# A change to a kernel

A Trainium2 kernel in raw Bass. Each change is traced through the code before it is run; then its result is given, and at the end why.

## The inputs

From the reference program:

~~~python
D_MODEL = 2048
BATCH = 1
SEQ = 256
DEPTH = 2
HEAD_DIM = 128
FOX_HEADS = 8
DSA_HEADS = 8
IDX_HEADS = 16
IDX_DIM = 64
IDX_TOPK_MAX = 256
SWA_HEADS = 32
SWA_KV_HEADS = 4
SWA_HEAD_DIM = 64
SWA_WINDOW = 128
Q_BLOCK = 128
DSA_Q_BLOCK = 64
ROPE_THETA = 10000.0
EPS = 1e-6
NEG = -1e30
FOX_W = FOX_HEADS * HEAD_DIM
DSA_W = DSA_HEADS * HEAD_DIM
SWA_W = SWA_HEADS * SWA_HEAD_DIM
SWA_KV_W = SWA_KV_HEADS * SWA_HEAD_DIM
EVEN_SPLITS = [FOX_W, FOX_W, FOX_W, FOX_W, FOX_HEADS,
               DSA_W, DSA_W, DSA_W, DSA_W,
               IDX_HEADS * IDX_DIM, IDX_DIM, IDX_HEADS]
EVEN_IN = sum(EVEN_SPLITS)
ODD_SPLITS = [SWA_W, SWA_KV_W, SWA_KV_W, SWA_W]
ODD_IN = sum(ODD_SPLITS)
N_EVEN = (DEPTH + 1) // 2
N_ODD = DEPTH // 2
kernel_name = "hybrid_fox_dsa_swa_gated"
_drawn_inputs = setup_inputs
def setup_inputs(seed: int = 0) -> dict:
    key = jax.random.key(seed)
    ks = jax.random.split(key, 13)
    nrm = lambda k, shape, s: jax.random.normal(k, shape, jnp.float32) * s
    gain = lambda k, shape: 1.0 + 0.02 * jax.random.normal(k, shape, jnp.float32)
    return {
        "x": nrm(ks[0], (BATCH, SEQ, D_MODEL), 1.0),
        "norm_even": gain(ks[1], (N_EVEN, D_MODEL)),
        "w_in_even": nrm(ks[2], (N_EVEN, D_MODEL, EVEN_IN), D_MODEL ** -0.5),
        "b_f_even": nrm(ks[3], (N_EVEN, FOX_HEADS), 0.1),
        "g_qk_fox": gain(ks[4], (N_EVEN, 2, HEAD_DIM)),
        "g_qk_dsa": gain(ks[5], (N_EVEN, 2, HEAD_DIM)),
        "g_kidx": gain(ks[6], (N_EVEN, IDX_DIM)),
        "w_out_even": nrm(ks[7], (N_EVEN, FOX_W + DSA_W, D_MODEL), (FOX_W + DSA_W) ** -0.5),
        "norm_odd": gain(ks[8], (N_ODD, D_MODEL)),
        "w_in_odd": nrm(ks[9], (N_ODD, D_MODEL, ODD_IN), D_MODEL ** -0.5),
        "g_qk_swa": gain(ks[10], (N_ODD, 2, SWA_HEAD_DIM)),
        "sinks": nrm(ks[11], (N_ODD, SWA_HEADS), 0.5),
        "w_out_odd": nrm(ks[12], (N_ODD, SWA_W, D_MODEL), SWA_W ** -0.5),
    }
def setup_inputs(seed=0):
    import zlib
    import numpy as np
    out = dict(_drawn_inputs(seed))
    spreads = {}
    factors = {'norm_even': 3.835,
     'b_f_even': 4.288,
     'g_qk_fox': 8.0,
     'g_qk_dsa': 8.0,
     'g_kidx': 6.165,
     'norm_odd': 8.0,
     'g_qk_swa': 8.0,
     'sinks': 33.726}
    for name, (base, spread) in spreads.items():
        noise = np.random.default_rng([zlib.crc32(name.encode()), seed]).standard_normal(out[name].shape)
        drawn = base * np.exp(spread * noise) if base else spread * noise
        out[name] = __import__('jax').numpy.asarray(drawn.astype(out[name].dtype))
    for name, factor in factors.items():
        out[name] = (out[name] * factor).astype(out[name].dtype)
    return out
~~~

## The kernel

This version passes the check below. Parts that the changes do not touch are left out, as marked.

~~~python
from contextlib import ExitStack
import concourse.bass as bass
from concourse import mybir
F32 = mybir.dt.float32
F32R = mybir.dt.float32r
ALU = mybir.AluOpType
ACT = mybir.ActivationFunctionType
AX = mybir.AxisListType
P = 128
T = 2
CW = 512
# ... lines 12 to 17 stand in the diff
SCORES_AT = [1, 4, 7, 10]
FLIP_AT = [3, 6, 9, 12]
PV_AT = [4, 7, 10, 13]
YFLIP_AT = [6, 9, 12, 15]
class Steps:
    def __init__(self, eng, sem):
        self.eng, self.sem, self.n, self.base = eng, sem, 0, 0
    def did(self, instruction):
        instruction.then_inc(self.sem, 1)
        self.n += 1
    def settle(self):
        self.eng.wait_ge(self.sem, self.base + self.n)
    def enter(self, turn, per_turn):
        self.base, self.start, self.per = turn * per_turn, self.n, per_turn
    def leave(self, turns):
        assert self.n - self.start == self.per, (self.sem, self.n - self.start)
        self.n, self.base = self.start + self.per * turns, 0
def hybrid_trunk(nc, x, norm_even, w_in_even, b_f_even, g_qk_fox, g_qk_dsa, g_kidx, w_out_even,
                 norm_odd, w_in_odd, g_qk_swa, sinks, w_out_odd, rope, out):
    D = x.shape[2]
    KT = D // P
    OC = D // CW
    V = KT // VK
# ... lines 41 to 43 left out
    SH, SKV, SD = 32, 4, 64
# ... lines 45 to 53 left out
    GROUP0 = 3
    OUT0 = GROUP0 + 16
    KV = OUT0 + OC
    SWA0 = KV + 1
    OUT1 = SWA0 + 8
    NCH = OUT1 + OC
    OUT_ORDER = ([(0, s) for s in range(6)] + [(1, s) for s in range(6)] + [(0, 6), (0, 7), (1, 6), (1, 7)]
                 + [(c, s) for c in (2, 3) for s in range(8)])
    ctx = ExitStack()
    with ctx:
        def sb(name, shape, dt=F32):
            return ctx.enter_context(nc.sbuf_tensor(name, shape, dt))
        def sem(name):
            return ctx.enter_context(nc.semaphore(name))
# ... lines 68 to 73 left out
        bias = sb("bias", [P, 12, 3 * P])
# ... lines 75 to 78 left out
        sq = sb("sq", [P, T, CW])
        tmp = sb("tmp", [P, T, CW])
        vals = sb("vals", [P, T, CW])
        gate = sb("gate", [P, T, CW])
        qT, kT = sb("qT", [P, 4, T * P]), sb("kT", [P, 4, T * P])
# ... lines 84 to 88 left out
        norms = sb("norms", [P, 2 * KT])
        small = sb("small", [P, 360])
        col = iter(range(0, 360))
        def cols(n):
            a = [next(col) for _ in range(n)][0]
            return small[:, a:a + n]
        one_c = cols(1)
        ssq = cols(8).rearrange("p (t c) -> p t c", t=T)
        ssum = cols(T)
        var, lnv, r0, na, nb, rinv = (cols(16) for _ in range(6))
        rstd, nrstd = cols(T), cols(T)
        negmax = cols(8).rearrange("p (b a t) -> p b a t", b=2, a=2)
# ... lines 101 to 106 stand in the diff
        bf_b = cols(H0)
        zf, nzf, azf, mzf, ezf, lzf, logf = (cols(T * H0).rearrange("p (t h) -> p t h", t=T) for _ in range(7))
        cq = cols(T * H0).rearrange("p (t h) -> p t h", t=T)
        top8 = cols(8)
        ssumq = cols(16)
        spare = cols(1)
        tri = ysb[:, :, :, :].rearrange("p b t n -> p (b t n)")[:, 0:2 * P]
        norm_rows = qT[0:2 * KT, 0, 0:P]
        rope_sb = kT[:, :, :].rearrange("p h n -> p (h n)")[:, 0:T * (HD + SD)].rearrange("p (t n) -> p t n", t=T)
# ... lines 116 to 122 left out
        lf_b = [vals[:, :, :].rearrange("p t (h n) -> p t h n", h=4), gate[:, :, :].rearrange("p t (h n) -> p t h n", h=4)]
        ps_proj = [ctx.enter_context(nc.psum_tensor(f"ps_proj{i}", [P, CW], F32)) for i in range(4)]
        ps_s = ctx.enter_context(nc.psum_tensor("ps_s", [P, CW], F32))
        ps_t = ctx.enter_context(nc.psum_tensor("ps_t", [P, CW], F32))
# ... lines 127 to 133 stand in the diff
        hi_ready, lo_ready, visit_done = sem("hi_ready"), sem("lo_ready"), sem("visit_done")
        chunk_read = sem("chunk_read")
        out_added = sem("out_added")
        consts_ready = sem("consts_ready")
        tables_ready = sem("tables_ready")
        norms_flipped, norms_ready = sem("norms_flipped"), sem("norms_ready")
        x_flipped, xhi_ready, xlo_ready = sem("x_flipped"), sem("xhi_ready"), sem("xlo_ready")
        squares_ready = sem("squares_ready")
        var_ready, root_ready = sem("var_ready"), sem("root_ready")
        rstd_ready = sem("rstd_ready")
        qk_read, qk_normed, qk_swapped, qk_ready = sem("qk_read"), sem("qk_normed"), sem("qk_swapped"), sem("qk_ready")
        qk_flipped, qkT_ready = sem("qk_flipped"), sem("qkT_ready")
        vals_ready, sig_ready, gate_ready = sem("vals_ready"), sem("sig_ready"), sem("gate_ready")
        scores_done, max_ready, prob_ready = sem("scores_done"), sem("max_ready"), sem("prob_ready")
        prob_flipped, probT_ready = sem("prob_flipped"), sem("probT_ready")
        pv_done, y_ready, y_flipped, yhi_ready, ylo_ready = (
            sem("pv_done"), sem("y_ready"), sem("y_flipped"), sem("yhi_ready"), sem("ylo_ready"))
        kv_picked, sinks_picked = sem("kv_picked"), sem("sinks_picked")
        ix_swapped, ix_roped, ix_flipped, ixT_ready = sem("ix_swapped"), sem("ix_roped"), sem("ix_flipped"), sem("ixT_ready")
        ik_swapped, ik_read = sem("ik_swapped"), sem("ik_read")
        logits_done, relu_ready, weighed = sem("logits_done"), sem("relu_ready"), sem("weighed")
        gate_abs, gate_soft, logf_ready, lfb_ready = sem("gate_abs"), sem("gate_soft"), sem("logf_ready"), sem("lfb_ready")
        cq_done, cq_ready, ck_done, ck_read = sem("cq_done"), sem("cq_ready"), sem("ck_done"), sem("ck_read")
        dve_did, act_did, pool_did = sem("dve_did"), sem("act_did"), sem("pool_did")
        w0 = w_in_even[0].rearrange("(k p) n -> p k n", p=P)
        w1 = w_in_odd[0].rearrange("(k p) n -> p k n", p=P)
        wo0 = w_out_even[0].rearrange("(k p) n -> p k n", p=P)
        wo1 = w_out_odd[0].rearrange("(k p) n -> p k n", p=P)
# ... lines 162 to 168 stand in the diff
            turns = 2 * c + s // RAW
            if isinstance(c, int) and c < GROUP0:
                return 16 * (turns + 1) + (16 * (turns - 3) if c == 2 else 0)
            return 16 * (turns + 1) + 32
        def event_of(kind, k=0):
            return {"rstd0": 0, "ik": 1, "even": 2 + k, "rstd1": 10, "kv": 11, "odd": 12 + k}[kind]
# ... lines 175 to 181 stand in the diff
                return sp.dma_start(w_raw[:, s % RAW, :, at:at + width],
                                    src[:, k:k + VK, bass.ds(first_col, width)]).then_inc(w_landed[s % RAW], 16)
            def ring_free(c, s):
                if not isinstance(c, int) or V * c + s >= RAW:
# ... lines 186 to 191 stand in the diff
                        weights(c, s, w0, AF, H0, at=IW)
            with sp.Fori(0, 2) as kind:
                with sp.Fori(0, 2) as half:
                    with sp.Fori(0, 4) as part:
                        for s in range(V):
                            c = kind * 8 + half * 4 + part + GROUP0
                            ring_free(c, s)
                            weights(c, s, w0, kind * DSA + half * CW + part * FW)
            sp.wait_ge(weighed, 9 + 9)
            for c in range(OC):
                sp.dma_start(resid[:, :, c * CW:(c + 1) * CW], x_dram[:, :, c * CW:(c + 1) * CW]).then_inc(resid_landed, 16)
            for v, (c, s) in enumerate(OUT_ORDER):
# ... lines 204 to 217 left out
            for c in range(OC):
                sp.wait_ge(out_added, OC + c + 1)
                sp.dma_start(out_dram[:, :, c * CW:(c + 1) * CW], resid[:, :, c * CW:(c + 1) * CW]).then_inc(out_stored, 16)
            sp.wait_ge(out_stored, 16 * OC)
        @block.tensor
        def _(pe):
            def project(c, s, bank, acts_hi, acts_lo, kt=None, width=CW, first=False, last=False):
                k0 = VK * s if kt is None else kt
                pe.wait_ge(lo_ready, V * c + s + 1)
                for k in range(VK):
                    for t in range(T):
                        o = ps_proj[2 * bank + t][:, 0:width]
                        a_hi = acts_hi[:, k0 + k, t * P:(t + 1) * P]
                        a_lo = acts_lo[:, k0 + k, t * P:(t + 1) * P]
                        h, l = w_hi[:, s % HL, k, 0:width], w_lo[:, s % HL, k, 0:width]
                        nc.tensor.matmul(o, a_hi, h, start=first and k == 0, stop=False)
# ... lines 234 to 249 stand in the diff
                if layer == 0:
                    pe.wait_ge(x_landed[c], 16)
                else:
                    pe.wait_ge(out_added, c + 1)
                if c >= 2:
                    pe.wait_ge(xlo_ready, OC * layer + c - 1)
                for k in range(4):
                    for t in range(T):
                        a = (k % 2) * 2 * P + t * P
                        mm = nc.tensor.transpose(banks[k // 2][:, a:a + P],
                                                 resid[:, t, c * CW + k * P:c * CW + (k + 1) * P], ident[:, :])
                mm.then_inc(x_flipped, 1)
# ... lines 262 to 286 left out
            def flip_prob(n, j, odd):
                pe.wait_ge(prob_ready, n + 1)
                for a in range(2 if odd else 1):
                    bank = (ps_p, ps_s)[a]
# ... lines 291 to 320 left out
            def attention(h, base, group, odd):
# ... lines 322 to 324 left out
                for j in range(4):
                    if h == PV_AT[j]:
                        (pv_odd if odd else pv_even)(base + j, j, group)
                for j in range(4):
                    if h == FLIP_AT[j]:
                        flip_prob(base + j, j, odd)
                for j in range(4):
                    if h == SCORES_AT[j]:
                        (scores_odd if odd else scores_even)(base + j, j, group)
            def output_stage(layer):
# ... lines 335 to 343 stand in the diff
                        pe.wait_ge(ylo_ready, base)
                    if v == 12:
# ... lines 346 to 348 left out
                    if layer == 0 and v == 20:
                        flip_x(1, 0)
                    if layer == 0 and v == 23:
                        flip_x(1, 1)
                    if layer == 0 and v == 29:
                        flip_x(1, 2)
                    project(c0 + v // V, v % V, (c0 + c) % 2, y_hi, y_lo, kt=VK * s, first=s == 0, last=s == 7)
# ... lines 356 to 375 stand in the diff
                        nc.tensor.matmul(ps_o[:, H0:2 * H0], tri[:, P:2 * P], logf[:, 0, :], start=True, stop=False)
                        nc.tensor.matmul(ps_o[:, H0:2 * H0], tri[:, 0:P], logf[:, 1, :], start=False, stop=True)\
                            .then_inc(cq_done, 1)
                    if 5 <= h < 9:
# ... lines 380 to 383 left out
                        bank = (ps_s, ps_t, ps_p, ps_o)[i]
                        for b in range(2):
                            for t in range(T):
                                a = b * 2 * P + t * P
                                mm = nc.tensor.transpose(bank[:, a:a + P], ix[:, t, (2 * i + b) * P:(2 * i + b + 1) * P],
# ... lines 389 to 409 left out
                    if 11 <= h < 19:
# ... lines 411 to 414 left out
                        for a, bank in enumerate((ps_s, ps_p)):
                            r = slice(a * ID, (a + 1) * ID)
                            nc.tensor.matmul(bank[:, 0:P], ixT[r, i, 0:P], ikT[r, 0:P], start=True, stop=True)
                            mm = nc.tensor.matmul(bank[:, P:3 * P], ixT[r, i, P:2 * P], ikT[r, :], start=True, stop=True)
# ... lines 419 to 424 left out
            pe.wait_ge(ck_read, 4)
            with pe.Fori(0, 3) as turn:
# ... lines 427 to 433 stand in the diff
                        if h in (22, 23):
                            flip_qk(turn * 4 + 6 + h - 22, h - 22)
            output_stage(0)
# ... lines 437 to 447 stand in the diff
                        flip_qk(18 + (h - 13) // 2, (h - 13) // 2)
            with pe.Fori(0, 3) as turn:
# ... lines 450 to 456 stand in the diff
            output_stage(1)
        @block.scalar
        def _(act):
            own = Steps(act, act_did)
            def split_hi(c, s, width=CW):
                act.wait_ge(w_landed[s % RAW], landed_count(c, s))
                if not isinstance(c, int) or V * c + s >= HL:
                    act.wait_ge(visit_done, V * c + s - HL + 1)
# ... lines 465 to 474 stand in the diff
                    act.wait_ge(x_landed[c], 16)
                else:
                    act.wait_ge(out_added, c + 1)
                if OC * layer + c:
                    act.wait_ge(squares_ready, OC * layer + c)
                for t in range(T):
                    i = nc.scalar.activation(tmp[:, t, :], resid[:, t, c * CW:(c + 1) * CW], ACT.Square,
                                             accum_out=ssq[:, t, c:c + 1])
                i.then_inc(squares_ready, 1)
                act.wait_ge(x_flipped, OC * layer + c + 1)
# ... lines 485 to 489 left out
            def root(e, n):
# ... lines 491 to 493 left out
                nc.scalar.activation(r0[:, 0:n], lnv[:, 0:n], ACT.Exp, scale=-0.5).then_inc(root_ready, 1)
            def read_index(c):
# ... lines 496 to 498 left out
                width = chunk_width(c)
# ... lines 500 to 502 left out
                i.then_inc(chunk_read, 1)
            def read_qk(c, bank, width, k, settled):
# ... lines 505 to 507 left out
                if settled is not None:
                    act.wait_ge(gate_ready, settled)
                for t in range(T):
                    ps = ps_proj[2 * bank + t][:, 0:width]
                    if width == CW:
                        q_to, s_to = qk[:, t, :], sq[:, t, :]
                    else:
                        q_to, s_to = (b[:, :, :].rearrange("p t n -> p (t n)")[:, t * width:(t + 1) * width] for b in (qk, sq))
                    nc.scalar.activation(q_to, ps, ACT.Copy, scale=rstd[:, t:t + 1])
                    i = nc.scalar.activation(s_to, ps, ACT.Square, scale=rstd[:, t:t + 1])
                i.then_inc(qk_read, 1)
            def copy_marker(to):
                own_i = nc.scalar.activation(lnv[:, 15:16], one_c, ACT.Copy)
                own_i.then_inc(to, 1)
            def read_vals(c, bank, at=0, width=CW):
                act.wait_ge(visit_done, (c + 1) * V)
                for t in range(T):
                    i = nc.scalar.activation(vals[:, t, 0:width], ps_proj[2 * bank + t][:, at:at + width],
                                             ACT.Copy, scale=rstd[:, t:t + 1])
                i.then_inc(vals_ready, 1)
# ... lines 528 to 537 stand in the diff
                nc.scalar.activation(sq[:, :, :], sq[:, :, :], ACT.Exp, scale=-1.0).then_inc(sig_ready, 1)
            def move_qkT(step, half, to):
                act.wait_ge(qk_flipped, step + 1)
                nc.scalar.activation(to[:, 2 * half:2 * half + 2, :].rearrange("p b n -> p (b n)"), ps_t[:, :], ACT.Copy)\
                    .then_inc(qkT_ready, 1)
            def exp_scores(n, j, odd):
                act.wait_ge(max_ready, n + 1)
# ... lines 545 to 555 stand in the diff
                for a in range(2 if odd else 1):
                    i = nc.scalar.activation(probT[:, a, :], (ps_p, ps_s)[a][:, 0:3 * P], ACT.Copy)
                i.then_inc(probT_ready, 1)
            def y_hi_part(n, kt):
                act.wait_ge(y_flipped, n + 1)
                nc.scalar.activation(y_hi[:, kt, :], ps_o[:, 2 * P:4 * P], ACT.Copy).then_inc(yhi_ready, 1)
            def attention(h, base, kt, odd):
# ... lines 563 to 565 left out
                for j in range(4):
                    if h == FLIP_AT[j]:
                        move_probT(base + j, j, odd)
                for j in range(4):
                    if h == SCORES_AT[j]:
                        exp_scores(base + j, j, odd)
# ... lines 572 to 585 stand in the diff
                            if v == at:
                                x_hi_part(1, c)
# ... lines 588 to 595 stand in the diff
                            (flat[:, 4 * HD + ID:4 * HD + ID + 2 * SD],
                             g_qk_swa.rearrange("a b d -> a (b d)")[0].partition_broadcast(P)),
                            (sinks_b, sinks[0].partition_broadcast(P)),
                            (bf_b, b_f_even[0].partition_broadcast(P))):
                act.dma_start(to, src).then_inc(small_landed, 16)
            act.wait_ge(consts_ready, 2)
# ... lines 602 to 608 stand in the diff
            root(event_of("rstd0"), T)
            for c in range(GROUP0):
                for s in range(V):
                    ahead(c, s, chunk_width(c + 1))
                    if c >= 1 and s == 0:
                        read_index(c - 1)
            for part in range(4):
                for s in range(V):
                    h = V * part + s
                    ahead(GROUP0 + part, s)
                    if h == 0:
# ... lines 620 to 624 left out
                        nc.scalar.activation(lzf, ezf, ACT.Ln, bias=one_c).then_inc(gate_soft, 1)
                    if 5 <= h < 9:
                        act.wait_ge(ix_flipped, h - 4)
                        nc.scalar.activation(ixT[:, 2 * (h - 5):2 * (h - 5) + 2, :].rearrange("p b n -> p (b n)"),
                                             (ps_s, ps_t, ps_p, ps_o)[h - 5][:, :], ACT.Copy).then_inc(ixT_ready, 1)
                    if h == 9:
                        act.wait_ge(ix_flipped, 5)
                        nc.scalar.activation(ikT[:, :], ps_t[:, 0:2 * P], ACT.Copy).then_inc(ixT_ready, 1)
# ... lines 633 to 654 left out
                    if h == 3 * V:
                        read_vals(GROUP0 + 2, (GROUP0 + 2) % 2)
                        copy_marker(chunk_read)
            with act.Fori(0, 3) as turn:
                own.enter(turn, 5)
                c0 = turn * 4 + GROUP0 + 4
                for part in range(4):
                    for s in range(V):
                        h = V * part + s
# ... lines 664 to 670 stand in the diff
                            copy_marker(chunk_read)
                        if h == V + 2:
                            root(turn * 2 + event_of("even", 2), 8)
                        if h in (14, 15):
                            move_qkT(turn * 4 + 4 + h - 14, h - 14, qT)
                        if h == 2 * V:
                            read_qk(c0 + 1, (GROUP0 + 1) % 2, CW, turn * 2 + 3, None)
                            copy_marker(chunk_read)
# ... lines 679 to 692 left out
            for part in range(2):
                for s in range(V):
# ... lines 695 to 705 left out
                    if h == V:
                        read_qk(SWA0, 0, CW, 9, None)
                        copy_marker(chunk_read)
                    if h == V + 2:
                        root(event_of("odd", 0), 16)
                    if h in (13, 15):
                        move_qkT(18 + (h - 13) // 2, (h - 13) // 2, qT)
            with act.Fori(0, 3) as turn:
                own.enter(turn, 4)
                c0 = turn * 2 + SWA0 + 2
                for part in range(2):
                    for s in range(V):
                        h = V * part + s
# ... lines 719 to 725 stand in the diff
                        if h == V:
                            read_qk(c0, 0, CW, turn + 10, turn + 5)
                            copy_marker(chunk_read)
                        if h == V + 2:
                            root(turn + event_of("odd", 1), 16)
                        if h in (14, 15):
                            move_qkT(turn * 2 + 20 + h - 14, h - 14, qT)
# ... lines 733 to 735 left out
        def _(dve):
            own = Steps(dve, dve_did)
            v_ = nc.vector
            def split_lo(c, s, width=CW):
                dve.wait_ge(hi_ready, V * c + s + 1)
# ... lines 741 to 750 stand in the diff
                for k in range(4):
                    kt = 4 * c + k
                    i = v_.scalar_tensor_tensor(out=x_lo[:, kt, :], in0=banks[k // 2][:, (k % 2) * 2 * P:(k % 2 + 1) * 2 * P],
                                                scalar=norms[:, KT * layer + kt:KT * layer + kt + 1],
                                                in1=x_hi[:, kt, :], op0=ALU.mult, op1=ALU.subtract)
                i.then_inc(xlo_ready, 1)
            def variance(ss, n, count):
                own.settle()
                v_.tensor_scalar(var[:, 0:n], ss, 1.0 / count, EPS, ALU.mult, ALU.add).then_inc(var_ready, 1)
            def refine(e, n, to):
                dve.wait_ge(var_ready, e + 1)
                dve.wait_ge(root_ready, e + 1)
                own.did(v_.tensor_tensor(na[:, 0:n], r0[:, 0:n], r0[:, 0:n], ALU.mult))
# ... lines 764 to 770 left out
            def stream_rstd(layer):
                dve.wait_ge(squares_ready, OC * (layer + 1))
# ... lines 773 to 775 left out
                v_.tensor_scalar(nrstd, rstd, -1.0, None, ALU.mult).then_inc(rstd_ready, 1)
# ... lines 777 to 784 left out
            def qk_norm(e, nh, dh):
# ... lines 786 to 788 left out
                v_.tensor_tensor(h, h, rinv[:, 0:n].unsqueeze(2).to_broadcast([P, n, dh]), ALU.mult).then_inc(qk_normed, 1)
            def qk_cos(k, nh, dh, table):
                dve.wait_ge(qk_normed, k + 1)
                own.did(v_.tensor_tensor(per_tile(tmp, nh, dh), per_tile(qk, nh, dh),
                                         table.unsqueeze(2).to_broadcast([P, T, nh, dh]), ALU.mult))
            def qk_rope(k, nh, dh, twice=False):
                dve.wait_ge(qk_swapped, k + 1)
                own.settle()
                if twice:
                    to = qk[:, :, :].rearrange("p t (h a d) -> p t h a d", a=2, d=dh)
                    own.did(v_.tensor_tensor(to[:, :, :, 0, :], per_tile(tmp, nh, dh), per_tile(sq, nh, dh), ALU.add))
                    v_.tensor_tensor(to[:, :, :, 1, :], per_tile(tmp, nh, dh), per_tile(sq, nh, dh), ALU.add)\
# ... lines 801 to 809 stand in the diff
                own.did(v_.tensor_tensor(prob[:, j % 2, 0, :], ps_s[:, 0:3 * P], bias[:, slot, :], ALU.subtract))
                own.settle()
                v_.tensor_reduce(negmax[:, j % 2, 0, 0:1], prob[:, j % 2, 0, 0:P], AX.X, ALU.max, negate=True)
                v_.tensor_reduce(negmax[:, j % 2, 0, 1:2], prob[:, j % 2, 0, P:3 * P], AX.X, ALU.max, negate=True)\
                    .then_inc(max_ready, 1)
            def shift_scores_odd(n, j):
                dve.wait_ge(consts_ready, 2)
                dve.wait_ge(scores_done, n + 1)
                own.did(v_.tensor_copy(spare, sink_now[:, 0:1]))
                for a, bank in enumerate((ps_s, ps_t)):
                    for t, r in enumerate((slice(0, P), slice(P, 3 * P))):
                        own.did(v_.tensor_tensor_reduce(prob[:, j % 2, a, r], bank[:, r], mask[:, r], 1.0,
# ... lines 822 to 827 stand in the diff
                dve.wait_ge(pv_done, n + 1)
                na_ = 2 if odd else 1
                if odd:
                    own.did(v_.tensor_tensor(rowsum[:, j % 2, :, :], rowsum[:, j % 2, :, :], esink[:, j % 2, :, :], ALU.add))
# ... lines 832 to 835 left out
                for a in range(na_):
                    for t in range(T):
                        o = a * w
                        i = v_.scalar_tensor_tensor(out=ysb[:, j % 2, t, o:o + w], in0=ps_o[:, t * P + o:t * P + o + w],
                                                    scalar=rsum[:, a, t:t + 1], in1=gate[:, t, j * P + o:j * P + o + w],
                                                    op0=ALU.mult, op1=ALU.mult)
                i.then_inc(y_ready, 1)
            def y_lo_part(n, kt):
                dve.wait_ge(yhi_ready, n + 1)
                v_.tensor_tensor(y_lo[:, kt, :], ps_o[:, 2 * P:4 * P], y_hi[:, kt, :], ALU.subtract).then_inc(ylo_ready, 1)
# ... lines 846 to 858 left out
            def pick_sinks(group):
                v_.tensor_copy(sink_now, sinks_b[:, bass.ds(group * 8, 8)]).then_inc(sinks_picked, 1)
                dve.wait_ge(sinks_picked, group + 1)
            def add_output(layer, c, done):
                dve.wait_ge(visit_done, done)
                if layer == 0 and c == 0:
                    dve.wait_ge(resid_landed, 16 * OC)
                for t in range(T):
                    r = resid[:, t, c * CW:(c + 1) * CW]
                    i = v_.tensor_tensor(r, ps_proj[2 * ((OUT1 if layer else OUT0) + c) % 4 + t][:, :], r, ALU.add)
                i.then_inc(out_added, 1)
# ... lines 870 to 882 stand in the diff
                            add_output(layer, c, V * c0 + at)
                    if layer == 0:
# ... lines 885 to 892 stand in the diff
            stream_rstd(0)
            for c in range(GROUP0):
                for s in range(V):
                    ahead(c, s, chunk_width(c + 1))
            ik = ix[:, :, IK:IK + ID]
            iw = ix[:, :, IWT:IWT + IH]
            for part in range(4):
                for s in range(V):
                    h = V * part + s
                    ahead(GROUP0 + part, s)
                    if h == 0:
# ... lines 904 to 909 stand in the diff
                        variance(ssumq[:, 0:T], T, ID)
                        own.did(v_.tensor_tensor(zf, ix[:, :, IAF:IAF + H0], bf_b.unsqueeze(1).to_broadcast([P, T, H0]), ALU.add))
                        own.settle()
                        own.did(v_.tensor_scalar(nzf, zf, -1.0, None, ALU.mult))
# ... lines 914 to 916 left out
                        own.did(v_.tensor_scalar(iw, iw, IH ** -0.5, None, ALU.mult))
                        refine(event_of("ik"), T, rinv[:, 0:T])
                        for t in range(T):
                            i = v_.tensor_scalar(ikn[:, t, 1, :], ik[:, t, :], rinv[:, t:t + 1], None, ALU.mult)
                            own.did(i)
                        own.settle()
                        v_.tensor_tensor(ikn[:, :, 2, :], ikn[:, :, 1, :], tab64_c[:, 1, :, :], ALU.mult).then_inc(ik_read, 1)
                        dve.wait_ge(gate_soft, 1)
                        v_.tensor_tensor(logf, mzf, lzf, ALU.subtract).then_inc(logf_ready, 1)
# ... lines 926 to 1014 left out
                    if h == 28:
# ... lines 1016 to 1018 left out
                        for j in range(4):
                            own.did(v_.tensor_tensor(bias[:, 8 + j, 0:P], bias[:, 8 + j, 0:P], mask[:, 0:P], ALU.max))
                            i = v_.tensor_tensor(bias[:, 8 + j, 2 * P:3 * P], bias[:, 8 + j, 2 * P:3 * P],
# ... lines 1022 to 1025 left out
            with dve.Fori(0, 3) as turn:
                own.enter(turn, 20)
                c0 = turn * 4 + GROUP0 + 4
                kind = (turn + 1) >> 1
                for part in range(4):
# ... lines 1031 to 1038 stand in the diff
                                qk_variance(turn * 2 + 2 + b, 4, HD)
                            if h == (1 + b) * V + 2:
# ... lines 1041 to 1047 left out
            for s in range(V):
                ahead(KV, s)
# ... lines 1050 to 1054 left out
            for part in range(2):
                for s in range(V):
# ... lines 1057 to 1068 left out
                    if h == V + 2:
                        qk_norm(event_of("odd", 0), 8, SD)
                    if h == V + 3:
                        qk_cos(9, 8, SD, tab64_c[:, 2])
# ... lines 1073 to 1087 stand in the diff
                        if h == V + 2:
                            qk_norm(turn + event_of("odd", 1), 8, SD)
# ... lines 1090 to 1097 left out
        def _(pool):
# ... lines 1099 to 1114 left out
            pool.wait_ge(small_landed, N_SMALL)
# ... lines 1116 to 1119 left out
            def table(tc, ts, at, dh, rope_at, roped=True, gained=True, signal=None):
# ... lines 1121 to 1141 left out
                own.did(last) if signal is None else last.then_inc(signal, 1)
# ... lines 1143 to 1152 left out
            pool.wait_ge(chunk_read, 3)
# ... lines 1154 to 1166 left out
            def swap(k, nh, dh, table):
                pool.wait_ge(qk_normed, k + 1)
                h = dh // 2
                src = qk[:, :, :].rearrange("p t n -> p (t n)")[:, 0:T * nh * dh].rearrange("p (t h d) -> p t h d", t=T, d=dh)
# ... lines 1171 to 1173 left out
                g.tensor_tensor(dst[:, :, :, h:dh], src[:, :, :, 0:h],
                                table[:, :, h:dh].unsqueeze(2).to_broadcast([P, T, nh, h]), ALU.mult).then_inc(qk_swapped, 1)
# ... lines 1176 to 1224 left out
~~~

## The check

Each version is built for the chip and then run in the instruction-level simulator with its race detector on. The run must end, and the outputs must be finite and agree with the reference within bounds. A version can fail by a data race, a semaphore race, a deadlock, NaN or inf, wrong values, a read of memory that it has not written, or a refusal by the build. The simulator fills memory that was never written with NaN and refuses most reads of bytes that still belong to an earlier tile. The race detector takes semaphore waits and drains, with what follows from them, as order. Queue order serves between TensorE's matmuls and transposes, except in the row-tile case below; on another engine it does not order a compute instruction's write after an earlier compute instruction's read, whatever the distance. It also counts as data races, when nothing orders them, two engines on one PSUM bank and 32-partition quadrant, reads included; two matmuls from different row tiles of one tiling mode into one bank and quadrant; and two Pool instructions in which different Q7 cores both read or both write the same 16 partitions, the cores being counted from each operand's start partition. A wait on an engine's compute instruction covers its earlier compute instructions. Most reads of SBUF or PSUM bytes last written under another tensor's name are refused, padding included.

## Change 1, to the kernel above

~~~diff
--- before.py
+++ after.py
@@ -12,6 +12,7 @@
 VK = 2
 RAW = 4
 HL = 4
+LEAD = HL - 1
 EPS = 1e-6
 MASKED = 1e30
 TAKEN = -3e38
@@ -101,6 +102,7 @@
         rowmax = cols(8).rearrange("p (b a t) -> p b a t", b=2, a=2)
         rowsum = cols(8).rearrange("p (b a t) -> p b a t", b=2, a=2)
         esink = cols(8).rearrange("p (b a t) -> p b a t", b=2, a=2)
+        sinkdiff = cols(8).rearrange("p (b a t) -> p b a t", b=2, a=2)
         rsum = cols(4).rearrange("p (a t) -> p a t", a=2)
         sink_now = cols(8)
         sinks_b = cols(SH)
@@ -127,7 +129,7 @@
         ps_p = ctx.enter_context(nc.psum_tensor("ps_p", [P, CW], F32))
         ps_o = ctx.enter_context(nc.psum_tensor("ps_o", [P, CW], F32))
         x_landed = [sem(f"x_landed{c}") for c in range(4)]
-        small_landed = sem("small_landed")
+        small_landed, norms_landed = sem("small_landed"), sem("norms_landed")
         resid_landed = sem("resid_landed")
         w_landed = [sem(f"w_landed{i}") for i in range(RAW)]
         out_stored = sem("out_stored")
@@ -162,7 +164,7 @@
         x_dram = x[0].rearrange("(t p) d -> p t d", p=P)
         out_dram = out[0].rearrange("(t p) d -> p t d", p=P)
         rope_dram = rope.rearrange("(t p) d -> p t d", p=P)
-        N_SMALL = 16 * 9
+        N_SMALL = 16 * 7
         def chunk_width(c):
             return (IW, IW, IW + H0)[c] if isinstance(c, int) and c < GROUP0 else CW
         def landed_count(c, s):
@@ -175,7 +177,7 @@
         block = ctx.enter_context(nc.Block())
         @block.sync
         def _(sp):
-            for c in range(OC):
+            def load_x(c):
                 sp.dma_start(resid[:, :, c * CW:(c + 1) * CW], x_dram[:, :, c * CW:(c + 1) * CW]).then_inc(x_landed[c], 16)
             def weights(c, s, src, first_col, width=CW, at=0, k_tile=None):
                 k = VK * s if k_tile is None else k_tile
@@ -186,6 +188,8 @@
                     sp.wait_ge(lo_ready, V * c + s - RAW + 1)
             for c in range(GROUP0):
                 for s in range(V):
+                    if c == 0 and s < OC:
+                        load_x(s)
                     ring_free(c, s)
                     weights(c, s, w0, IQ + IW * c, IW)
                     if c == GROUP0 - 1:
@@ -234,16 +238,11 @@
                         nc.tensor.matmul(o, a_hi, l, start=False, stop=False)
                         mm = nc.tensor.matmul(o, a_lo, h, start=False, stop=last and k == VK - 1)
                 mm.then_inc(visit_done, 1)
-            def chunk_visit(c, s, bank, layer, width=CW):
-                if s == 0:
-                    if not isinstance(c, int) or c >= 2:
-                        act_chunks = c - 1 if layer == 0 else c - 1 - OC
-                        if isinstance(c, int) and c in (KV, SWA0):
-                            pe.wait_ge(out_added, c - KV + OC - 1)
-                        else:
-                            pe.wait_ge(chunk_read, act_chunks)
-                if isinstance(c, int) and (c in (0, KV)) and s % 2 == 0:
-                    pe.wait_ge(xlo_ready, OC * layer + s // 2 + 1)
+            def chunk_visit(c, s, bank, free=None, width=CW):
+                if s == 0 and free is not None:
+                    pe.wait_ge(*free)
+                if isinstance(c, int) and c in (0, KV) and s % 2 == 0:
+                    pe.wait_ge(xlo_ready, (OC if c else 0) + s // 2 + 1)
                 project(c, s, bank, x_hi, x_lo, width=width, first=s == 0, last=s == V - 1)
             def flip_x(layer, c):
                 banks = (ps_s, ps_t) if c % 2 == 0 else (ps_p, ps_o)
@@ -335,9 +334,10 @@
                 c0 = OUT1 if layer else OUT0
                 base = 16 * layer + 12
                 for v, (c, s) in enumerate(OUT_ORDER):
-                    if v < 12 and v % 6 == 0:
-                        if layer == 0 or c < 2:
-                            pe.wait_ge(chunk_read, (19 if layer == 0 else 28) - 1 + c)
+                    if v == 0:
+                        pe.wait_ge(chunk_read, 20 if layer else 15)
+                    if v == 6:
+                        pe.wait_ge(gate_ready, 4 * layer + 4)
                     if s == 0 and c >= 2:
                         pe.wait_ge(out_added, OC * layer + c - 1)
                     if v == 0:
@@ -356,20 +356,21 @@
                     if v < 12:
                         attention(v, base, 3, layer == 1)
             pe.wait_ge(consts_ready, 1)
-            pe.wait_ge(small_landed, N_SMALL)
+            pe.wait_ge(norms_landed, 2 * 16)
             nc.tensor.transpose(ps_proj[3][:, 0:2 * KT], norm_rows, ident[0:2 * KT, 0:2 * KT]).then_inc(norms_flipped, 1)
-            for c in range(OC):
+            for c in range(2):
                 flip_x(0, c)
             for c in range(GROUP0):
                 for s in range(V):
-                    if c == 1 and s == 0:
-                        pe.wait_ge(norms_ready, 1)
-                    chunk_visit(c, s, c % 2, 0, chunk_width(c))
+                    if c == 0 and s in (2, 4):
+                        flip_x(0, s // 2 + 1)
+                    free = (None, (norms_ready, 1), (chunk_read, 1))[c]
+                    chunk_visit(c, s, c % 2, free, chunk_width(c))
             pe.wait_ge(consts_ready, 2)
             for part in range(4):
                 for s in range(V):
                     h = V * part + s
-                    chunk_visit(GROUP0 + part, s, (GROUP0 + part) % 2, 0)
+                    chunk_visit(GROUP0 + part, s, (GROUP0 + part) % 2, (chunk_read, (2, 3, 4, 5)[part]))
                     if h == 3:
                         pe.wait_ge(logf_ready, 1)
                         nc.tensor.matmul(ps_o[:, 0:H0], tri[:, 0:P], logf[:, 0, :], start=True, stop=True)
@@ -427,7 +428,9 @@
                 for part in range(4):
                     for s in range(V):
                         h = V * part + s
-                        chunk_visit(turn * 4 + part + GROUP0 + 4, s, (GROUP0 + part) % 2, 0)
+                        free = ((chunk_read, turn * 3 + 6), (gate_ready, turn + 1), (chunk_read, turn * 3 + 7),
+                                (chunk_read, turn * 3 + 8))[part]
+                        chunk_visit(turn * 4 + part + GROUP0 + 4, s, (GROUP0 + part) % 2, free)
                         attention(h, turn * 4, turn, False)
                         if h in (14, 15):
                             flip_qk(turn * 4 + 4 + h - 14, h - 14)
@@ -437,11 +440,11 @@
             for s in range(V):
                 if s == 5:
                     flip_x(1, 3)
-                chunk_visit(KV, s, KV % 2, 1)
+                chunk_visit(KV, s, KV % 2, (out_added, OC - 1))
             for part in range(2):
                 for s in range(V):
                     h = V * part + s
-                    chunk_visit(SWA0 + part, s, part, 1)
+                    chunk_visit(SWA0 + part, s, part, ((out_added, OC), (chunk_read, 16))[part])
                     if h in (5, 6):
                         flip_qk(16 + h - 5, h - 5)
                     if h in (13, 15):
@@ -450,7 +453,7 @@
                 for part in range(2):
                     for s in range(V):
                         h = V * part + s
-                        chunk_visit(turn * 2 + part + SWA0 + 2, s, part, 1)
+                        chunk_visit(turn * 2 + part + SWA0 + 2, s, part, ((chunk_read, turn + 17), (gate_ready, turn + 5))[part])
                         attention(h, turn * 4 + 16, turn, True)
                         if h in (14, 15):
                             flip_qk(turn * 2 + 20 + h - 14, h - 14)
@@ -465,10 +468,10 @@
                 nc.scalar.activation(w_hi[:, s % HL, :, 0:width], w_raw[:, s % RAW, :, 0:width], ACT.Copy)\
                     .then_inc(hi_ready, 1)
             def ahead(c, s, next_width=CW):
-                if s < V - 2:
-                    split_hi(c, s + 2, chunk_width(c))
+                if s < V - LEAD:
+                    split_hi(c, s + LEAD, chunk_width(c))
                 else:
-                    split_hi(c + 1, s + 2 - V, next_width)
+                    split_hi(c + 1, s + LEAD - V, next_width)
             def x_hi_part(layer, c):
                 banks = (ps_s, ps_t) if c % 2 == 0 else (ps_p, ps_o)
                 if layer == 0:
@@ -528,10 +531,8 @@
             def read_gate(c, bank):
                 act.wait_ge(visit_done, (c + 1) * V)
                 for t in range(T):
-                    ps = ps_proj[2 * bank + t][:, :]
-                    nc.scalar.activation(gate[:, t, :], ps, ACT.Copy, scale=rstd[:, t:t + 1])
-                    i = nc.scalar.activation(sq[:, t, :], ps, ACT.Exp, scale=nrstd[:, t:t + 1])
-                    own.did(i)
+                    own.did(nc.scalar.activation(sq[:, t, :], ps_proj[2 * bank + t][:, :], ACT.Exp, scale=nrstd[:, t:t + 1]))
+            def sigmoid():
                 own.settle()
                 own.did(nc.scalar.activation(sq[:, :, :], sq[:, :, :], ACT.Ln, bias=one_c))
                 own.settle()
@@ -545,11 +546,10 @@
                 for a in range(2 if odd else 1):
                     for t in range(T):
                         r = (slice(0, P), slice(P, 3 * P))[t]
-                        if odd:
-                            nc.scalar.activation(esink[:, j % 2, a, t:t + 1], sink_now[:, 2 * j + a:2 * j + a + 1], ACT.Exp,
-                                                 bias=negmax[:, j % 2, a, t:t + 1])
                         i = nc.scalar.activation(prob[:, j % 2, a, r], prob[:, j % 2, a, r], ACT.Exp,
                                                  bias=negmax[:, j % 2, a, t:t + 1], accum_out=rowsum[:, j % 2, a, t:t + 1])
+                if odd:
+                    i = nc.scalar.activation(esink[:, j % 2, :, :], sinkdiff[:, j % 2, :, :], ACT.Exp)
                 i.then_inc(prob_ready, 1)
             def move_probT(n, j, odd):
                 act.wait_ge(prob_flipped, n + 1)
@@ -572,14 +572,15 @@
             def output_stage(layer):
                 c0 = OUT1 if layer else OUT0
                 for v in range(len(OUT_ORDER)):
-                    if not (layer and v >= len(OUT_ORDER) - 2):
+                    if not (layer and v >= len(OUT_ORDER) - LEAD):
                         ahead(c0 + v // V, v % V)
                     if v == 0:
                         read_gate(c0 - 1, (c0 - 1) % 2)
-                        copy_marker(chunk_read)
+                    if v == 2:
+                        sigmoid()
                     if layer and v == 1:
                         act.wait_ge(sinks_picked, 4)
-                    for h in ((v,) if v < 12 else (12, 13) if v == 12 else (14, 15) if v == 13 else ()):
+                    for h in ((v,) if v < 12 else range(12, 16) if v == 12 else ()):
                         attention(h, 16 * layer + 12, 12, layer == 1)
                     if layer == 0:
                         for c, at in enumerate((20, 23, 29)):
@@ -588,8 +589,9 @@
             flat = qk[:, :, :].rearrange("p t n -> p (t n)")
             act.preload_act_table_set("natural_log_exp_and_others")
             for to, src in ((qT[0:KT, 0, 0:P], norm_even[0].rearrange("(k p) -> k p", p=P)),
-                            (qT[KT:2 * KT, 0, 0:P], norm_odd[0].rearrange("(k p) -> k p", p=P)),
-                            (rope_sb, rope_dram),
+                            (qT[KT:2 * KT, 0, 0:P], norm_odd[0].rearrange("(k p) -> k p", p=P))):
+                act.dma_start(to, src).then_inc(norms_landed, 16)
+            for to, src in ((rope_sb, rope_dram),
                             (flat[:, 0:2 * HD], g_qk_fox.rearrange("a b d -> a (b d)")[0].partition_broadcast(P)),
                             (flat[:, 2 * HD:4 * HD], g_qk_dsa.rearrange("a b d -> a (b d)")[0].partition_broadcast(P)),
                             (flat[:, 4 * HD:4 * HD + ID], g_kidx[0].partition_broadcast(P)),
@@ -602,7 +604,7 @@
             act.wait_ge(norms_flipped, 1)
             nc.scalar.activation(norms[:, :], ps_proj[3][:, 0:2 * KT], ACT.Copy).then_inc(norms_ready, 1)
             act.wait_ge(norms_ready, 1)
-            for s in range(2):
+            for s in range(LEAD):
                 split_hi(0, s, IW)
             for c in range(OC):
                 x_hi_part(0, c)
@@ -664,7 +666,8 @@
                         ahead(c0 + part, s)
                         if h == 0:
                             read_gate(c0 - 1, (GROUP0 + 3) % 2)
-                            copy_marker(chunk_read)
+                        if h == 2:
+                            sigmoid()
                         attention(h, turn * 4, turn * 4, False)
                         if h == V:
                             read_qk(c0, GROUP0 % 2, CW, turn * 2 + 2, turn + 1)
@@ -719,7 +722,8 @@
                         ahead(c0 + part, s)
                         if h == 0:
                             read_gate(c0 - 1, 1)
-                            copy_marker(chunk_read)
+                        if h == 2:
+                            sigmoid()
                         if h == 1:
                             act.wait_ge(sinks_picked, turn + 1)
                         attention(h, turn * 4 + 16, turn * 4, True)
@@ -741,10 +745,10 @@
                 v_.tensor_tensor(w_lo[:, s % HL, :, 0:width], w_raw[:, s % RAW, :, 0:width],
                                  w_hi[:, s % HL, :, 0:width], ALU.subtract).then_inc(lo_ready, 1)
             def ahead(c, s, next_width=CW):
-                if s < V - 2:
-                    split_lo(c, s + 2, chunk_width(c))
+                if s < V - LEAD:
+                    split_lo(c, s + LEAD, chunk_width(c))
                 else:
-                    split_lo(c + 1, s + 2 - V, next_width)
+                    split_lo(c + 1, s + LEAD - V, next_width)
             def x_lo_part(layer, c):
                 banks = (ps_s, ps_t) if c % 2 == 0 else (ps_p, ps_o)
                 dve.wait_ge(xhi_ready, OC * layer + c + 1)
@@ -801,9 +805,12 @@
                         .then_inc(qk_ready, 1)
                 else:
                     v_.tensor_tensor(heads(qk, nh, dh), heads(tmp, nh, dh), heads(sq, nh, dh), ALU.add).then_inc(qk_ready, 1)
-            def make_gate(k):
+            def make_gate(k, bank):
                 dve.wait_ge(sig_ready, k + 1)
-                v_.tensor_tensor(gate[:, :, :], gate[:, :, :], sq[:, :, :], ALU.mult).then_inc(gate_ready, 1)
+                for t in range(T):
+                    i = v_.scalar_tensor_tensor(out=gate[:, t, :], in0=ps_proj[2 * bank + t][:, :], scalar=rstd[:, t:t + 1],
+                                                in1=sq[:, t, :], op0=ALU.mult, op1=ALU.mult)
+                i.then_inc(gate_ready, 1)
                 dve.wait_ge(gate_ready, k + 1)
             def shift_scores_even(n, j, slot):
                 dve.wait_ge(scores_done, n + 1)
@@ -822,6 +829,9 @@
                                                         sink_now[:, 2 * j + a:2 * j + a + 1], ALU.subtract, ALU.max,
                                                         rowmax[:, j % 2, a, t:t + 1]))
                 own.settle()
+                own.did(v_.tensor_tensor(sinkdiff[:, j % 2, :, :],
+                                         sink_now[:, 2 * j:2 * j + 2].unsqueeze(2).to_broadcast([P, 2, T]),
+                                         rowmax[:, j % 2, :, :], ALU.subtract))
                 v_.tensor_scalar(negmax[:, j % 2, :, :], rowmax[:, j % 2, :, :], -1.0, None, ALU.mult).then_inc(max_ready, 1)
             def make_y(n, j, odd):
                 dve.wait_ge(prob_ready, n + 1)
@@ -870,13 +880,13 @@
             def output_stage(layer):
                 c0 = OUT1 if layer else OUT0
                 for v in range(len(OUT_ORDER)):
-                    if not (layer and v >= len(OUT_ORDER) - 2):
+                    if not (layer and v >= len(OUT_ORDER) - LEAD):
                         ahead(c0 + v // V, v % V)
-                    if v == 0:
-                        make_gate(3 + 4 * layer)
+                    if v == 3:
+                        make_gate(3 + 4 * layer, (c0 - 1) % 2)
                     if layer and v == 0:
                         pick_sinks(3)
-                    for h in ((v,) if v < 12 else (12, 13) if v == 12 else (14, 15) if v == 13 else ()):
+                    for h in ((v,) if v < 12 else range(12, 16) if v == 12 else ()):
                         attention(h, 16 * layer + 12, 8, 12, layer == 1)
                     for c, at in enumerate((14, 16, 24)):
                         if v == at:
@@ -885,8 +895,7 @@
                         for c, at in enumerate((20, 23, 29)):
                             if v == at:
                                 x_lo_part(1, c)
-            dve.wait_ge(small_landed, N_SMALL)
-            for s in range(2):
+            for s in range(LEAD):
                 split_lo(0, s, IW)
             for c in range(OC):
                 x_lo_part(0, c)
@@ -904,6 +913,7 @@
                         dve.wait_ge(chunk_read, 3)
                         dve.wait_ge(consts_ready, 2)
                         dve.wait_ge(tables_ready, 1)
+                        dve.wait_ge(small_landed, N_SMALL)
                         own.did(v_.tensor_tensor(ikn[:, :, 0, :], ik, ik, ALU.mult))
                         own.settle()
                         own.did(v_.tensor_reduce(ssumq[:, 0:T], ikn[:, :, 0, :], AX.X, ALU.add))
@@ -1031,8 +1041,8 @@
                     for s in range(V):
                         h = V * part + s
                         ahead(c0 + part, s)
-                        if h == 0:
-                            make_gate(turn)
+                        if h == 3:
+                            make_gate(turn, (GROUP0 + 3) % 2)
                         attention(h, turn * 4, turn * 4, turn * 4, False)
                         for b in range(2):
                             if h == (1 + b) * V + 1:
@@ -1073,15 +1083,16 @@
                     if h == V + 4:
                         qk_rope(9, 8, SD)
             with dve.Fori(0, 3) as turn:
-                own.enter(turn, 34)
+                own.enter(turn, 38)
                 c0 = turn * 2 + SWA0 + 2
                 for part in range(2):
                     for s in range(V):
                         h = V * part + s
                         ahead(c0 + part, s)
                         if h == 0:
-                            make_gate(turn + 4)
                             pick_sinks(turn)
+                        if h == 3:
+                            make_gate(turn + 4, 1)
                         attention(h, turn * 4 + 16, 0, turn * 4, True)
                         if h == V + 1:
                             qk_variance(turn + 10, 8, SD)
~~~

### Trace

Step 1. Hunks in the diff's order.
- `LEAD = HL - 1` is 3, a new constant.
- `sinkdiff = cols(8)...` takes eight more columns of `small`.
- New semaphore `norms_landed`; `N_SMALL` goes from 144 to 112.
- SP: the x loads become `load_x(s)`, issued between the weight loads of chunk 0.
- PE `chunk_visit`: the bank-free wait is passed in as `free`; `layer` goes.
- PE `output_stage`: new waits on `chunk_read` and `gate_ready`.
- PE start: waits `norms_landed`; only `flip_x(0, 0)` and `flip_x(0, 1)` come before chunk 0, while flips 2 and 3 come at s = 2 and s = 4.
- PE turn loops and KV/SWA: explicit `free` pairs.
- ACT and DVE `ahead`: distance 2 becomes `LEAD`; the starting loops become `range(LEAD)`.
- ACT `read_gate` no longer writes `gate`; `sigmoid()` is separate; its markers on `chunk_read` go.
- ACT `exp_scores`: one Exp over `sinkdiff`, which now raises `prob_ready`.
- DVE `make_gate` reads `ps_proj` and `rstd`; it runs at h == 3 (v == 3).
- DVE `shift_scores_odd` writes `sinkdiff`; per-turn count 34 to 38.
- Attention steps 12 to 15 of the output stages all run at v == 12.
- DVE waits `small_landed` later, before `bf_b` is read.

Step 2. Do the columns fit in 360? The sum is 1+8+2+96+4+8 = 119 through `negmax`. Then `rowmax`, `rowsum`, `esink` and `sinkdiff` give 151, `rsum` 155, `sink_now` 163, `sinks_b` 195, `bf_b` 203, seven of 16 give 315, `cq` 331, `top8` 339, `ssumq` 355 and `spare` 356. They fit.

Step 3. Small loads. Two DMAs raise `norms_landed` to 32 and PE waits `2 * 16`. Seven remain on `small_landed`: rope, fox, dsa, kidx, swa, sinks and b_f, which makes 112. Both waits are for the full count, the only value the Trainium skill's DMA page lets stand for landed data. DVE waits `N_SMALL` before `bf_b`. Closed.

Step 4. SP in chunk 0: `load_x(s)` for s = 0 to 3. `ring_free` returns at once for `V * c + s < RAW`, so none of the four x loads sits behind a blocked wait. No hang begins here.

Step 5. The start, with V = KT // VK = 16 // 2 = 8. PE runs flips 0 and 1 (`x_flipped` = 2), then the loop:

`if c == 0 and s in (2, 4): flip_x(0, s // 2 + 1)`

- s = 0: `project` waits `lo_ready` 1, and `chunk_visit` waits `xlo_ready` 1.
- s = 1: `lo_ready` 2.
- s = 2: `flip_x(0, 2)` waits `xlo_ready` 1 for bank reuse and raises `x_flipped` to 3. The visit then waits `xlo_ready` 2 and `lo_ready` 3.
- s = 3: no flip; the visit waits `lo_ready` 4.
- s = 4: only here does `flip_x(0, 3)` raise `x_flipped` to 4.

Question: who raises `lo_ready` to 4 before s = 4 is reached?

Step 6. DVE's start is `for s in range(LEAD): split_lo(0, s, IW)`, with s = 0, 1, 2, so `lo_ready` reaches 3. Then come `x_lo_part(0, c)` for c = 0 to 3, then `stream_rstd(0)`, and only then the loop with `ahead(0, 0, ...)`. There s = 0 < V - LEAD = 5, which gives `split_lo(0, 3)`, the fourth increment. It therefore stands behind `x_lo_part(0, 3)`, which waits `xhi_ready` 4.

ACT has the same shape: `split_hi(0, 0..2)`, then `x_hi_part(0, c)` for c = 0 to 3, `root(...)`, and then `ahead(0, 0)` with `split_hi(0, 3)`. `x_hi_part(0, 3)` waits `act.wait_ge(x_flipped, OC * layer + c + 1)`, which is 4.

The cycle is: PE visit 3 waits `lo_ready` 4; `split_lo(0, 3)` is queued after `x_lo_part(0, 3)`; that waits `xhi_ready` 4; ACT's `x_hi_part(0, 3)` waits `x_flipped` 4; that flip is queued on PE after visit 3.

Step 7. Could anything break the cycle? Each `flip_x` raises `x_flipped` once, by `mm.then_inc(x_flipped, 1)`, and the printed `lo_ready` increment is in `split_lo`, one per call. The hunk for lines 602 to 608 is contiguous up to `x_hi_part(0, c)`, and `root` follows directly; the DVE hunk runs likewise up to `stream_rstd(0)`. The omitted tail of `x_hi_part` comes after its `x_flipped` wait, so it cannot help the blocked call. A split placed in an earlier `x_hi_part` call would have to be unseen, and `ahead(0, 0)` would then split s = 3 twice. With four starting splits, or the flip at s = 3, the order would work; three and s = 4 do not. The hang follows from the printed waits alone, on every schedule.

Step 8. Are the later bank-free counts sound? `chunk_read` rises for chunks 0 to 5 to 6. Chunk 7 waits 6, chunk 9 waits 7 and chunk 10 waits 8; each turn adds 3, reaching 15 for output stage 0. KV makes it 16, SWA0 17, and three turns 20. Gate chunk 6 sits in bank 0 and chunk 8 waits `gate_ready` 1. The output stages wait `gate_ready` 4 and 8 at v == 6. These agree.

Step 9. `make_gate`: in0 is PSUM, in1 and the scalar are SBUF, which is one PSUM tensor input. The bank cannot be rewritten before `gate_ready`, and ACT's Exp reads are settled before `sig_ready`. DVE's write of `gate` follows older `make_y` reads through `y_ready`, PE's later visits, `visit_done`, ACT and `sig_ready`. No race is found.

Step 10. `sinkdiff`: ACT's Exp waits `max_ready`, raised by the DVE instruction after the `sinkdiff` write. The slot is rewritten at j + 2, after PE's `flip_prob` has waited `prob_ready`, which now follows the Exp. Four added `did` calls per turn explain 38. The value sink minus `rowmax` equals the old sink plus `negmax`.

Step 11. Does the tighter `ahead` hang in steady state? `split_hi` at step h waits visits 0 to h-1. PE's visit h-1 needs the split of step h-4 and attention through h-2, which uses ACT steps up to h-2, except that visit 12 of an output stage needs attention through 15, which ACT runs at its own step 12. That advances, so only the start is at fault.

Step 12. Weighing: nothing before chunk 0's fourth visit looks faulty at build or as a race, and the later changes hold where printed. The forecast is a deadlock at the start: PE waits for `lo_ready` 4, DVE for `xhi_ready` 4 and ACT for `x_flipped` 4, with no output produced.

Verdict before the run: it deadlocks (chance of passing: 3 in 100).

### Result

The version deadlocked.

~~~text
DeadlockException: Deadlock detected!
simulate(): machine quiescent with 52 timeline(s) still parked — deadlock:
  core 0 I-3865: parked on SemWait { wait: SyncWait { sync_type: semaphore, id: 121, ant_name: Some("x_flipped"), wait_mode: sem_ge_imm, wait_value: Some(4), wait_reg: None }, receive_overhead_ns: 8 }
  core 0 I-5210: parked on SemWait { wait: SyncWait { sync_type: semaphore, id: 122, ant_name: Some("xhi_ready"), wait_mode: sem_ge_imm, wait_value: Some(4), wait_reg: None }, receive_overhead_ns: 7 }
[cut]
~~~

## Trying a fix

Step 6 found this fault. The first printed wait, `x_flipped` 4, is ACT's in `x_hi_part(0, 3)`; the second, `xhi_ready` 4, is DVE's in `x_lo_part(0, 3)`. The cut message omits PE's `lo_ready` 4. The repair must issue `flip_x(0, 3)` before visit 3.

~~~diff
--- before.py
+++ after.py
@@ -363,6 +363,6 @@
             for c in range(GROUP0):
                 for s in range(V):
-                    if c == 0 and s in (2, 4):
-                        flip_x(0, s // 2 + 1)
+                    if c == 0 and s in (2, 3):
+                        flip_x(0, s)
                     free = (None, (norms_ready, 1), (chunk_read, 1))[c]
                     chunk_visit(c, s, c % 2, free, chunk_width(c))
~~~

Visit 2 needs only `lo_ready` 3, which the starting splits give. `flip_x(0, 3)` then waits `xlo_ready` 2, which needs only flips 0 and 1, so ACT and DVE can reach split 3 before visit 3. No count, space or bank changes. The remaining risk is a hidden race around the moved `make_gate` or the `sq` and `gate` buffers, whose uses are partly left out; the printed waits favour a pass. Chance of passing: 77 in 100.

The patched version passed the check.

The run confirms that the moved flip ends the deadlock; the patched version was not run on a chip. It cures the fault and gives up only one visit of the last flip's delay. Two wordings need correction. Visit 2 does not need "only `lo_ready` 3": it also waits `xlo_ready` 2, which flips 0 and 1 allow. "must issue" is too strong, since step 7 names four starting splits as another way, not run; `ahead` would then have to be changed too, so that it does not split s = 3 a second time.

## Why change 1 failed

The rule that decides the case is that an engine's queue stops at an unmet wait, so a visit placed before a flip may need only splits that do not depend on that flip. Before the change all OC flips stood ahead of PE's loop, which protected its two starting splits. The cycle is made of semaphore waits alone, and the Trainium skill's hang page names unsatisfiable semaphore waits as a cause of hangs, so a chip should hang too; this was not run.

The trace in hindsight. The trace's forecast was right. Step 6 decided it by setting both starting loops beside PE's order, and step 7 excluded other increments from contiguous printed lines. The recounts hold: 356 columns, `N_SMALL` 112, `chunk_read` 15 and 20, 38 steps per turn. The patched version keeps every other part of the change, so the simulator accepts the waits and accesses that steps 8 to 11 checked. That settles nothing about the chip.

To carry over. When work such as the x flips is moved into a consumer loop, count how many visits the starting splits cover, and check that every flip the other engines' starting loops wait for is issued before the first visit beyond that count.
